# A change to a kernel

A Trainium2 kernel in Tile for eight cores. Each change is traced through the code before it is run; then its result is given, and at the end why.

## The inputs

From the reference program:

~~~python
D_MODEL = 1024
BATCH = 1
SEQ = 512
DEPTH = 1
GDN_HEADS = 8
GDN_HEAD_DIM = 128
GDN_WIDTH = GDN_HEADS * GDN_HEAD_DIM
CONV_WIDTH = 4
GDN_CHUNK = 64
FOX_HEADS = 16
FOX_HEAD_DIM = 64
FOX_WIDTH = FOX_HEADS * FOX_HEAD_DIM
FOX_BLOCK = 128
D_FF = -(-8 * D_MODEL // (3 * 256)) * 256
EPS = 1e-6
IN_SPLITS = (
    GDN_WIDTH, GDN_WIDTH, GDN_WIDTH,
    GDN_WIDTH,
    GDN_HEADS, GDN_HEADS,
    FOX_WIDTH, FOX_WIDTH, FOX_WIDTH,
    FOX_HEADS,
    FOX_WIDTH,
    D_MODEL, D_MODEL,
)
D_IN = sum(IN_SPLITS)
kernel_name = "hybrid_gdn_fox_gated_merge"
_drawn_inputs = setup_float32
def setup_float32(seed: int = 0) -> dict:
    key = jax.random.key(0)
    ks = jax.random.split(key, 20)
    f32 = jnp.float32
    def dense(k, fan_in, fan_out):
        return jax.random.normal(k, (DEPTH, fan_in, fan_out), f32) * fan_in ** -0.5
    def gain(k, n):
        return 1.0 + 0.02 * jax.random.normal(k, (DEPTH, n), f32)
    x = jax.random.normal(ks[0], (BATCH, SEQ, D_MODEL), f32)
    dt = jnp.exp(jax.random.uniform(ks[5], (DEPTH, GDN_HEADS), f32,
                                    minval=np.log(1e-3), maxval=np.log(1e-1)))
    return {
        "x": x,
        "norm_mix_w": gain(ks[1], D_MODEL),
        "w_in": dense(ks[2], D_MODEL, D_IN),
        "conv_w": jax.random.normal(ks[3], (DEPTH, CONV_WIDTH, 3 * GDN_WIDTH), f32) * CONV_WIDTH ** -0.5,
        "a_log": jnp.log(jax.random.uniform(ks[4], (DEPTH, GDN_HEADS), f32, minval=1.0, maxval=16.0)),
        "dt_bias": dt + jnp.log(-jnp.expm1(-dt)),
        "gdn_norm_w": gain(ks[6], GDN_HEAD_DIM),
        "fox_f_bias": jax.random.uniform(ks[7], (DEPTH, FOX_HEADS), f32, minval=1.0, maxval=4.0),
        "w_branch_a": dense(ks[8], GDN_WIDTH, D_MODEL),
        "w_branch_b": dense(ks[9], FOX_WIDTH, D_MODEL),
        "w_out": dense(ks[10], D_MODEL, D_MODEL),
        "norm_ffn_w": gain(ks[11], D_MODEL),
        "w_gate": dense(ks[12], D_MODEL, D_FF),
        "w_up": dense(ks[13], D_MODEL, D_FF),
        "w_down": dense(ks[14], D_FF, D_MODEL),
        "norm_final_w": 1.0 + 0.02 * jax.random.normal(ks[15], (D_MODEL,), f32),
    }
def setup_float32(seed=0):
    import zlib
    import numpy as np
    out = dict(_drawn_inputs(seed))
    spreads = {}
    factors = {'norm_mix_w': 4.354, 'gdn_norm_w': 8.0, 'norm_ffn_w': 13.378, 'norm_final_w': 8.189}
    for name, (base, spread) in spreads.items():
        noise = np.random.default_rng([zlib.crc32(name.encode()), seed]).standard_normal(out[name].shape)
        drawn = base * np.exp(spread * noise) if base else spread * noise
        out[name] = __import__('jax').numpy.asarray(drawn.astype(out[name].dtype))
    for name, factor in factors.items():
        out[name] = (out[name] * factor).astype(out[name].dtype)
    return out
def setup_inputs():
    return {k: jnp.asarray(v).astype(jnp.bfloat16) for k, v in setup_float32(0).items()}
~~~

## The kernel

This version passes the check below. Parts that the changes do not touch are left out, as marked.

~~~python
import numpy as np
import ml_dtypes
from concourse import mybir, bass
AF = mybir.ActivationFunctionType
OP = mybir.AluOpType
BF = mybir.dt.bfloat16
F32 = mybir.dt.float32
AX = ("core_a", "core_b", "hbm")
GRP = [list(range(8))]
def input_shard_spec():
    return {
        "w_gate": (None, None, AX),
        "w_up": (None, None, AX),
        "w_down": (None, AX, None),
        "a_log": (None, AX),
        "dt_bias": (None, AX),
        "fox_f_bias": (None, AX),
    }
def _consts():
    i = np.arange(128)
    ident = np.eye(128)
    triu = (i[:, None] <= i[None, :]).astype(np.float32)
    sl = (i[:, None] > i[None, :]).astype(np.float32)
    cm = np.where(i[None, :] > i[:, None], -1e30, 0.0)
    masks = []
    for b in (1, 2, 4, 8, 16, 32, 64):
        j, c = i[:, None], i[None, :]
        m = (j // (2 * b) == c // (2 * b)) & ((c // b) % 2 == 1) & ((j // b) % 2 == 0)
        masks.append(m.astype(np.float32))
    big = np.stack([triu, sl, cm] + masks, 1).reshape(128, -1)
    return ident.astype(ml_dtypes.bfloat16), big.astype(ml_dtypes.bfloat16)
def kernel(tc, ins, outs):
    nc = tc.nc
    x = ins["x"][0]
    out = outs[0][0]
    w = ins["w_in"][0]
    V, A, PE, G = nc.vector, nc.scalar, nc.tensor, nc.gpsimd
    c_id, c_big = _consts()
    t_id = nc.inline_tensor(c_id, name="c_id")
    t_big = nc.inline_tensor(c_big, name="c_big")
    pid = nc.sync.partition_id()
    def mm(o, l, r, start, stop, tr=False):
        return PE.matmul(o, l, r, start=start, stop=stop, skip_group_check=True, is_transpose=tr or None)
    def act(o, i, f, **k):
        return A.activation(o, i, f, **k)
    def table(name):
        A.preload_act_table_set(name)
    NLE, EXP = "natural_log_exp_and_others", "exp_and_others"
    ET = mybir.EngineType
    with tc.sbuf_pool(name="sb", bufs=1) as sb, tc.psum_pool(name="ps", bufs=1) as ps, \
            tc.manual_schedule(engines={ET.PE, ET.Activation, nc.vector.engine, nc.sync.engine}):
        def T(shape, dt, name, tag=None, bufs=None):
            tag = tag or SHARE.get(name)
            if tag is None:
                return sb.tile(shape, dt, name=name)
            return sb.tile(shape, dt, name=name, tag=tag, bufs=bufs or 1)
        SHARE = {}
        for tag, names in (
                ("xt1", "rb0"), ("xt2", "rb1"),
                ("w_k", "dn00"), ("w_v", "dn01"), ("w_q", "dn10"), ("w_z", "dn11"),
                ("w_fq", "rd00"), ("w_fk", "rd01"), ("w_fv", "rd10"), ("w_fo", "rd11"),
                ("cb0", "junk1 HT00"), ("cb1", "junk3 HT01"), ("kq", "junk0"), ("uw", "junk2"),
                ("L3", "fw10"), ("L4", "fw11"), ("L5", "rso0"), ("L6", "rso1"), ("xt3", "HT11"), ("th_k", "thz"), ("th_v", "tho"), ("egb", "sq_q"),
                ("L0", "gu01"), ("L1", "gu10"), ("L2", "gu12"),
                ("diag", "eg"), ("pad_k", "pkb"), ("pad_v", "eb"), ("pad_q", "ea"), ("PT", "fall0"), ("wb", "fall1"), ("xt0", "HT10")):
            for n in [tag] + names.split():
                SHARE[n] = tag
        _n = [0]
        def _nm(a):
            _n[0] += 1
            return f"{a}{_n[0]}"
        def P(tag, shape, dt=F32):
            _n[0] += 1
            return ps.tile(shape, dt, name=f"{tag}{_n[0]}", tag=tag, bufs={"tu": 2, "w": 1, "y": 2, "x": 3}[tag])
        zero = T([128, 512], BF, "zero")
        V.memset(zero[:], 0.0)
        eps = T([128, 2], F32, "eps")
        V.memset(eps[:, 0:1], 1e-6)
        V.memset(eps[:, 1:2], 5.12e-10)
        ones = T([128, 128], BF, "ones")
        V.memset(ones[:], 1.0)
        ones1k = T([128, 128], BF, "ones1k")
        V.memset(ones1k[:], 1.0 / 1024)
        ones128 = T([128, 128], BF, "ones128")
        V.memset(ones128[:], 1.0 / 128)
        half4 = T([128, 4], F32, "half4")
        V.memset(half4[:], -0.5)
        sgn = T([128, 4, 4], F32, "sgn")
        V.memset(sgn[:], -1.0)
        V.memset(sgn[:, :, 0:1], 1.0)
        coef = T([128, 4], F32, "coef")
        V.memset(coef[:], -1.0)
        cwr = T([128, 128], BF, "cwr")
        nfr = T([128, 128], BF, "nfr")
        nrow = T([128, 128], BF, "nrow")
        bias4 = T([128, 4], BF, "bias4")
        V.memset(bias4[:], 0.0)
        warm = P("w", [128, 512])
        def keep_warm(n):
            for _ in range(n):
                mm(warm[:], zero[:, 0:128], zero[:], True, True)
        table(NLE)
        xt = [T([128, 1024], BF, f"xt{i}") for i in range(4)]
        ident = T([128, 128], BF, "ident")
        big = T([128, 10, 128], BF, "big")
        alog = T([128, 1], BF, "alog")
        w4 = T([128, 8, 4], BF, "w4")
        nc.scalar.dma_start(out=nrow[0:8, :], in_=ins["norm_mix_w"][0].rearrange("(k p) -> k p", p=128))
        gpid = nc.gpsimd.partition_id()
        for c in (1, 2, 0):
            nc.gpsimd.dma_start(out=cwr[4 * c:4 * c + 4, :], in_=ins["conv_w"][0][:, bass.ds(gpid * 128 + 1024 * c, 128)])
        nc.gpsimd.dma_start(out=alog[:], in_=ins["a_log"][0:1, 0:1].partition_broadcast(128))
        nc.gpsimd.dma_start(out=nfr[0:8, :], in_=ins["norm_ffn_w"][0].rearrange("(k p) -> k p", p=128))
        nc.gpsimd.dma_start(out=nfr[8:16, :], in_=ins["norm_final_w"].rearrange("(k p) -> k p", p=128))
        nc.gpsimd.dma_start(out=nfr[16:17, :], in_=ins["gdn_norm_w"][0:1, :])
        nc.gpsimd.dma_start(out=bias4[:, 0:1], in_=ins["dt_bias"][0:1, 0:1].partition_broadcast(128))
        nc.gpsimd.dma_start(out=bias4[:, 2:4], in_=ins["fox_f_bias"][0:1, 0:2].partition_broadcast(128))
        for i in range(2):
            nc.sync.dma_start(out=xt[i][:], in_=x[i * 128:(i + 1) * 128, :])
# ... lines 120 to 123 left out
        def load_w(name, off):
            t = T([128, 8, 128], BF, "w_" + name)
            nc.sync.dma_start(out=t[:], in_=w[:, bass.ds(pid * 128 + off, 128)].rearrange("(k p) c -> p k c", p=128))
            ws[name] = t
        load_w("k", 1024)
        load_w("fk", 5136)
        nc.sync.dma_start(out=w4[:, :, 0:1], in_=w[:, bass.ds(pid + 4096, 1)].rearrange("(k p) c -> p k c", p=128))
        nc.sync.dma_start(out=w4[:, :, 1:2], in_=w[:, bass.ds(pid + 4104, 1)].rearrange("(k p) c -> p k c", p=128))
# ... lines 132 to 134 left out
        load_w("q", 0)
        load_w("fq", 4112)
        load_w("z", 3072)
        load_w("fv", 6160)
        load_w("fo", 7200)
        xm = T([128, 1024], BF, "xm")
        V.memset(xm[64:128, :], 0.0)
# ... lines 142 to 150 left out
        TRIU, SL, CM = big[:, 0, :], big[:, 1, :], big[:, 2, :]
        MASK = [big[:, 3 + i, :] for i in range(7)]
# ... lines 153 to 159 left out
        cols = T([128, 40], F32, "cols")
        nmw, cwc, nfw, nlw, gnw = cols[:, 0:8], cols[:, 8:20], cols[:, 20:28], cols[:, 28:36], cols[:, 36:37]
        pcl = P("tu", [128, 40])
        mm(pcl[:, 0:8], nrow[0:8, :], ident[0:8, 0:8], True, True)
        def flat(t):
            return t[:].rearrange("p a b -> p (a b)")
        def bcol(c, k, n=128):
            return c.unsqueeze(2).to_broadcast([128, k, n])
        pkh = [P("y", [128, 2, 128]) for _ in range(2)]
        def k_tile(i):
            for k in range(8):
                mm(pkh[i // 2][:, i % 2, :], ws["k"][:, k, :], xnT[i][:, k, :], i % 2 == 0 and k == 0, k == 7)
        dgs = []
        def x_scale(i):
            junk = T([128, 1024], BF, f"junk{i}")
            if i < 2:
                act(junk[:, 0:512], xt[i][:, 0:512], AF.Square, accum_out=ssx[:, i:i + 1])
                V.tensor_tensor_reduce(junk[:, 512:1024], xt[i][:, 512:1024], xt[i][:, 512:1024], 1.0 / 1024, 1e-6, OP.mult, OP.add, accum_out=ssv[:, i:i + 1])
            else:
                act(junk[:], xt[i][:], AF.Square, accum_out=ssx[:, i:i + 1])
            act(lnx[:, i:i + 1], ssx[:, i:i + 1], AF.Ln, scale=1.0 / 1024, bias=ssv[:, i:i + 1] if i < 2 else eps[:, 0:1])
            act(rsx[:, i:i + 1], lnx[:, i:i + 1], AF.Exp, scale=-0.5)
        def x_diag(i):
            dg = T([128, 128], BF, f"dg{i}", "dg", 2)
            V.tensor_scalar(dg[:], ident[:], rsx[:, i:i + 1], None, OP.mult)
            dgs.append(dg)
        def x_tr(i):
            pts = [P("x" if i % 2 == 0 else "tu", [128, 4, 128]) for _ in range(2)]
            for hh in range(2):
                for k in range(4):
                    mm(pts[hh][:, k, :], xt[i][:, (4 * hh + k) * 128:(4 * hh + k + 1) * 128], dgs[i][:], k == 0, True)
            return pts
        def x_ev(i, pts, hh, on_act):
            if on_act:
                for k in range(4):
                    act(xnT[i][:, 4 * hh + k, :], pts[hh][:, k, :], AF.Copy, scale=nmw[:, 4 * hh + k:4 * hh + k + 1])
            else:
                V.tensor_tensor(xnT[i][:, 4 * hh:4 * hh + 4, :], pts[hh][:], bcol(nmw[:, 4 * hh:4 * hh + 4], 4), OP.mult)
        pads = {}
        for name in ("k", "v", "q"):
            pads[name] = T([128, 3 + 512], BF, "pad_" + name)
            V.memset(pads[name][:, 0:3], 0.0)
        gt = T([128, 4, 4], F32, "gt")
        beta = T([128, 4], F32, "beta")
        gtri = T([128, 4, 128], BF, "gtri")
        ghl = T([128, 2, 4, 4], BF, "ghl")
        def g_tile(i):
            for k in range(8):
                mm(pg[:, i, :], xnT[i][:, k, :], w4[:, k, :], i == 0 and k == 0, k == 7)
# ... lines 209 to 231 left out
        p3 = x_tr(3)
        A.copy(pads["k"][:, 3:259], flat(pkh[0]))
        pcl2 = P("w", [128, 40])
        mm(pcl2[:, 8:20], cwr[0:12, :], ident[0:12, 0:12], True, True)
        mm(pcl2[:, 20:37], nfr[0:17, :], ident[0:17, 0:17], False, True)
        V.tensor_copy(cols[:, 8:37], pcl2[:, 8:37])
        x_ev(3, p3, 0, False)
        x_ev(3, p3, 1, True)
        V.tensor_scalar(coef[:, 0:1], coef[:, 0:1], -1.0, None, OP.mult)
        pg = P("w", [128, 4, 4])
        k_tile(2)
        diag = T([128, 12, 128], BF, "diag")
        def mkdiag(c):
            G.tensor_tensor(diag[:, 4 * c:4 * c + 4, :], ident[:].unsqueeze(1).to_broadcast([128, 4, 128]),
                            bcol(cwc[:, 4 * c:4 * c + 4], 4), OP.mult)
        mkdiag(1)
        id2 = T([128, 128], BF, "id2")
        G.tensor_scalar(id2[:], ident[:], 2.0, None, OP.mult)
        fq = [T([128, 512], BF, f"fq{h}") for h in range(2)]
        G.memset(fq[0][64:128, :], 0.0)
        G.memset(fq[1][0:64, :], 0.0)
        VV = [T([128, 4, 128], BF, f"V{h}") for h in range(2)]
        G.memset(VV[0][:, :, 64:128], 0.0)
        G.memset(VV[1][:, :, 0:64], 0.0)
        hgw = T([128, 1], F32, "hgw")
        hnfw = T([128, 8], F32, "hnfw")
        em2 = T([128, 32, 2], F32, "em2")
        emask = T([128, 32], F32, "emask")
        idq = ident[:].rearrange("p (t q) -> p t q", q=4)
        cqq = T([128, 128], BF, "cqq")
        G.memset(cqq[:], 1.28e-4)
        def proj_chunks(name, p, swap=False):
            for i in range(4):
                for k in range(8):
                    l, r = (xnT[i][:, k, :], ws[name][:, k, :]) if swap else (ws[name][:, k, :], xnT[i][:, k, :])
                    mm(p[:, i, :], l, r, i == 0 and k == 0, k == 7)
                if i < 3:
                    yield 0.55
        c2 = {}
        cb = [T([128, 512], F32, f"cb{h}") for h in range(2)]
        cdram = tc.dram_tile([8, 128], F32, name="cdram")
        dT = T([128, 4, 128], BF, "dT")
        ecol = T([128, 3, 4], F32, "ecol")
        sk = T([128, 4], F32, "sk")
        r2 = T([128, 4], F32, "r2")
        nbr2 = T([128, 4], F32, "nbr2")
        rk = T([128, 4], F32, "rk")
        lt = T([128, 4, 128], BF, "lt")
        Uf = []
        q2k = {}
        def gates(mid):
            zt = T([128, 4, 4], F32, "zt")
            na = T([128, 4, 4], F32, "na")
            V.tensor_tensor(zt[:], pg[:], bias4[:].unsqueeze(1).to_broadcast([128, 4, 4]), OP.add)
            V.scalar_tensor_tensor(flat(na), flat(zt), -1.0, flat(zt), OP.mult, OP.min)
            act(na[:], na[:], AF.Exp)
            act(na[:], na[:], AF.Ln, bias=1.0)
            V.tensor_tensor(zt[:], zt[:], sgn[:], OP.mult)
            V.scalar_tensor_tensor(flat(zt), flat(zt), 0.0, flat(na), OP.max, OP.add)
            V.tensor_tensor(gt[:], zt[:], coef[:].unsqueeze(1).to_broadcast([128, 4, 4]), OP.mult)
            table(EXP)
            act(beta[:], gt[:, :, 1], AF.Exp)
            G.tensor_copy(ghl[:, 0, :, :], gt[:].rearrange("p n j -> p j n"))
            G.tensor_tensor(ghl[:, 1, :, :], gt[:].rearrange("p n j -> p j n"), ghl[:, 0, :, :], OP.subtract)
            mkdiag(2)
            mkdiag(0)
            G.tensor_scalar(hgw[:], gnw, 0.5, None, OP.mult)
            G.tensor_scalar(hnfw[:], nfw, 0.5, None, OP.mult)
            G.tensor_tensor(em2[:], idq[:, :, 0:2], idq[:, :, 2:4], OP.add)
            G.tensor_tensor(emask[:], em2[:, :, 0], em2[:, :, 1], OP.add)
            mid()
            V.tensor_tensor(gtri[:], TRIU.unsqueeze(1).to_broadcast([128, 4, 128]), bcol(gt[:, :, 0], 4), OP.mult)
        def load_gu(t, nm):
            for h in range(2):
                nc.sync.dma_start(out=t[:, 4 * h:4 * h + 4, 0:352], in_=ins[nm][0][512 * h:512 * h + 512, :].rearrange("(k p) c -> p k c", p=128))
        def gdn():
            k2 = T([128, 4, 128], BF, "c2_k")
            sqk = T([128, 4, 128], BF, "sqk")
            c2["k"] = k2
            th = T([128, 512], BF, "th_k")
            pad = pads["k"]
            for i in range(4):
                g_tile(i)
            k_tile(3)
            gates(lambda: V.tensor_copy(pad[:, 259:515], flat(pkh[1])))
            pcs = []
            def kconv(h):
                pc = P("tu", [128, 2, 128])
                for j in range(4):
                    mm(flat(pc), diag[:, 4 + j, :], pad[:, 256 * h + j:256 * h + j + 256], j == 0, j == 3)
                pcs.append(pc)
            kconv(0)
            yield 0.3
            kconv(1)
            yield 0.6
            pd = P("w", [128, 4, 128])
            mm(pd[:], SL, gtri[:], True, True)
            yield 0.4
            for h in range(2):
                act(th[:, 256 * h:256 * h + 256], flat(pcs[h]), AF.Tanh, scale=0.5)
            act(dT[:], pd[:], AF.Exp)
            for h in range(2):
                sl = slice(256 * h, 256 * h + 256)
                V.scalar_tensor_tensor(flat(k2)[:, sl], th[:, sl], 1.0, flat(pcs[h]), OP.add, OP.mult)
                V.tensor_tensor(flat(sqk)[:, sl], flat(k2)[:, sl], flat(k2)[:, sl], OP.mult)
            pcol = P("y", [128, 5, 4])
            for i in range(2):
                g0, gf = ghl[:, i, 0, :], ghl[:, i, 2:4, :]
                mm(pcol[:, 0, :], TRIU, g0, i == 0, i == 1)
                mm(pcol[:, 1, :], SL, g0, False, i == 1)
                mm(pcol[:, 2, :], ones[:], g0, False, i == 1)
                mm(pcol[:, 3:5, :], TRIU, gf, False, False)
                for s in (1, 2, 3):
                    mm(pcol[:, 3:5, s:4], ones[:], gf[:, :, 0:4 - s], False, i == 1 and s == 3)
            act(ecol[:], pcol[:, 0:3, :], AF.Exp)
            negc = T([128, 8], F32, "negc")
            act(negc[:].rearrange("p (h n) -> p h n", h=2), pcol[:, 3:5, :], AF.Copy, scale=-1.0)
            nc.sync.dma_start(out=cdram[:].rearrange("m p -> p m"), in_=negc[:], allow_slow_non_contiguous=True)
            for h in range(2):
                nc.sync.dma_start(out=cb[h][:], in_=cdram[4 * h:4 * h + 4, :].rearrange("(o m) p -> o (m p)", o=1).partition_broadcast(128))
            load_w("ma", 8224)
            load_w("mb", 9248)
            for h in range(2):
                nc.sync.dma_start(out=xm[32 * h:32 * h + 32, :], in_=x[bass.ds(pid * 32 + 256 * h, 32), :])
            for t, nm in ((wb, "w_branch_b"), (wa, "w_branch_a"), (wo, "w_out")):
                for k in range(8):
# ... lines 358 to 364 left out
            for n in range(4):
                mm(pG[:, n, :], k2[:, n, :], k2[:, n, :], n == 0, True)
            V.tensor_scalar(sk[:], pss[:], 4e-6, None, OP.add)
            V.reciprocal(r2[:], sk[:])
            V.scalar_tensor_tensor(nbr2[:], r2[:], -1.0, beta[:], OP.mult, OP.mult)
            G.tensor_tensor(rk[:], sk[:], half4[:], OP.pow)
            yield 0.6
            L = [None] + [T([128, 4, 128], BF, f"L{lv}") for lv in range(1, 7)]
            TUs = [[T([128, 4, 128], BF, f"tu{g}_{i}") for i in range(2)] for g in range(2)]
            idb = ident[:].unsqueeze(1).to_broadcast([128, 2, 128])
            for g in range(2):
                gs = slice(2 * g, 2 * g + 2)
                for n in (2 * g, 2 * g + 1):
                    V.scalar_tensor_tensor(lt[:, n, :], pG[:, n, :], nbr2[:, n:n + 1], dT[:, n, :], OP.mult, OP.mult)
                U1 = TUs[g][0][:, 2:4, :]
                V.tensor_tensor(U1, lt[:, gs, :], MASK[0].unsqueeze(1).to_broadcast([128, 2, 128]), OP.mult)
                V.tensor_tensor(U1, U1, idb, OP.add)
                for lv in (1, 2):
                    V.tensor_tensor(L[lv][:, gs, :], lt[:, gs, :], MASK[lv].unsqueeze(1).to_broadcast([128, 2, 128]), OP.mult)
            yield 2.2
            for lv in range(3, 7):
                G.tensor_tensor(L[lv][:], lt[:], MASK[lv].unsqueeze(1).to_broadcast([128, 4, 128]), OP.mult)
            TU = [P("tu", [128, 4, 128]) for _ in range(2)]
            for g in range(2):
                for c in range(2):
                    mm(TU[g][:, c, :], TUs[g][0][:, 2 + c, :], ident[:], c == 0, False)
                mm(TU[g][:, 2:4, :], ident[:], TUs[g][0][:, 2:4, :], False, False)
                (A.copy if g == 0 else V.tensor_copy)(TUs[g][0][:, 0:2, :], TU[g][:, 0:2, :])
                yield FILL
            for lv in range(1, 7):
                last = lv == 6
                Ys = [None, None]
                def ystage(g):
                    cur = TUs[g][(lv - 1) % 2]
                    pY = P("y", [128, 2, 128])
                    for c in range(2):
                        mm(pY[:, c, :], L[lv][:, 2 * g + c, :], cur[:, c, :], c == 0, True)
                    Y = T([128, 2, 128], BF, f"Y{lv}_{g}", f"Y{g}", 2)
                    (V.tensor_copy if g == 0 else A.copy)(Y[:], pY[:])
                    Ys[g] = Y
                def tstage(g):
                    cur, nxt, Y = TUs[g][(lv - 1) % 2], TUs[g][lv % 2], Ys[g]
                    for c in range(2):
                        if not last:
                            mm(TU[g][:, c, :], cur[:, 2 + c, :], Y[:, c, :], False, True)
                        mm(TU[g][:, 2 + c, :], Y[:, c, :], cur[:, 2 + c, :], False, True)
                    o = 2 if last else 0
                    (A.copy if g == 0 else V.tensor_copy)(nxt[:, o:4, :], TU[g][:, o:4, :])
                for st in (ystage, tstage):
                    for g in range(2):
                        st(g)
                        yield FILL
            Uf.extend(TUs[n // 2][0][:, 2 + n % 2, :] for n in range(4))
        FILL = 0.8
        hrinv = T([128, 4], F32, "hrinv")
        br = T([128, 4], F32, "br")
        esr = T([128, 4], F32, "esr")
        egb = T([128, 4, 128], BF, "egb")
        qe = T([128, 4, 128], BF, "qe")
        vk = T([128, 4, 2, 128], BF, "vk")
        kq = T([128, 4, 2, 128], BF, "kq")
        dTm = T([128, 4, 128], BF, "dTm")
        sq_q = T([128, 512], BF, "sq_q")
        zz = T([128, 512], BF, "zz")
        live = {}
        done = set()
        def proj(name, swap=False):
            def g():
                p = live[name] = P("x", [128, 4, 128])
                yield from proj_chunks(name, p, swap)
                yield 0.55
            return g
        def pad_ev(name):
            return lambda: A.copy(pads[name][:, 3:], flat(live[name]))
        def conv(s, name):
            def g():
                pc = live["c" + name] = P("x", [128, 512])
                for j in range(4):
                    mm(pc[:], diag[:, s * 4 + j, :], pads[name][:, j:j + 512], j == 0, j == 3)
                yield 1.05
            return g
        def conv_ev(name):
            th = T([128, 512], BF, "th_" + name)
            def s1():
                act(th[:], live["c" + name][:], AF.Tanh, scale=0.5)
            def s2():
                o = c2[name] = T([128, 4, 128], BF, "c2_" + name)
                V.scalar_tensor_tensor(flat(o), th[:], 1.0, live["c" + name][:], OP.add, OP.mult)
            return s1, s2
        def trans(nm):
            def g():
                p = live["t" + nm] = P("w", [128, 4, 128], BF)
                for n in range(4):
                    mm(p[:, n, :], c2[nm][:, n, :], ident[:], True, True, tr=True)
                yield 0.27
            return g
        def pk_ev():
            V.scalar_tensor_tensor(hrinv[:], sk[:], 0.5, rk[:], OP.mult, OP.mult)
            V.tensor_tensor(br[:], beta[:], rk[:], OP.mult)
            V.tensor_tensor(esr[:], ecol[:, 1, :], rk[:], OP.mult)
            G.tensor_tensor(dTm[:], dT[:], TRIU.unsqueeze(1).to_broadcast([128, 4, 128]), OP.mult)
            V.tensor_tensor(vk[:, :, 1, :], live["tk"][:], bcol(ecol[:, 0, :], 4), OP.mult)
        def pk_ev2():
            V.tensor_tensor(kq[:, :, 0, :], live["tk"][:], bcol(esr[:], 4), OP.mult)
        def pv_ev():
            V.tensor_tensor(vk[:, :, 0, :], live["tv"][:], bcol(hrinv[:], 4), OP.mult)
            done.add("v")
        def pe():
            p = live["e"] = P("w", [128, 4, 128])
            mm(p[:], ones[:], gtri[:], True, True)
            yield 0.27
        def pe_ev():
            act(egb[:], live["e"][:], AF.Exp)
            G.tensor_tensor(qe[:], c2["q"][:], egb[:], OP.mult)
            G.tensor_tensor(sq_q[:], flat(c2["q"]), flat(c2["q"]), OP.mult)
            done.add("e")
        def pqk():
            p = live["qk"] = P("w", [128, 4, 128])
            for n in range(4):
                mm(p[:, n, :], c2["k"][:, n, :], c2["q"][:, n, :], n == 0, True)
            yield 0.27
        def pqk_ev(ns):
            def f():
                for n in ns:
                    V.scalar_tensor_tensor(kq[:, n, 1, :], live["qk"][:, n, :], rk[:, n:n + 1], dTm[:, n, :], OP.mult, OP.mult)
                if 3 in ns:
                    done.add("qk")
            return f
        fkT = T([128, 512], BF, "fkT")
        def fk_ev():
            A.copy(fkT[:], flat(live["fk"]))
        def fq_ev():
            p = live["fq"]
            act(fq[0][0:64, :], flat(p)[0:64], AF.Copy, scale=0.125)
            act(fq[1][64:128, :], flat(p)[64:128], AF.Copy, scale=0.125)
        def fv_ev():
            p = live["fv"]
            for h in range(2):
                A.copy(VV[h][:, :, 64 * h:64 * h + 64], p[:, :, 64 * h:64 * h + 64])
        def z_ev():
            live["thz"] = T([128, 512], BF, "thz")
            act(live["thz"][:], flat(live["z"]), AF.Tanh, scale=0.5)
        def z_ev2():
            V.scalar_tensor_tensor(zz[:], live["thz"][:], 1.0, flat(live["z"]), OP.add, OP.mult)
            done.add("z")
        def fo_ev():
            tho = live["tho"] = T([128, 512], BF, "tho")
            act(tho[:], flat(live["fo"]), AF.Tanh, scale=0.5)
        pkb = T([128, 8, 64], BF, "pkb")
        pkm = T([128, 8, 2, 64], BF, "pkm")
        pka = T([128, 8, 64], BF, "pka")
        def m_ev(i, name):
            def f():
                act(pkm[:, :, i, :].rearrange("p s (h f) -> p h s f", h=2), flat(live[name]).rearrange("p (h s f) -> p h s f", h=2, s=8), AF.Tanh, scale=0.5)
            return f
        def pipe(items):
            pend = []
            def step():
                for e in list(pend):
                    e.pop(0)()
                    if not e:
                        pend.remove(e)
            def run(it):
                g, *evs = it
                inner = evs.pop() if isinstance(evs[-1], dict) else {}
                for i, c in enumerate(g()):
                    step()
                    yield c
                    if i in inner:
                        yield from run(inner[i])
                pend.append(evs)
            for it in items:
                yield from run(it)
                if it is items[-1]:
                    while pend:
                        step()
# ... lines 541 to 543 left out
        PT = T([128, 2, 4, 512], BF, "PT")
        pms = {}
        def fS(n):
            W = 128 * (n + 1)
            def g():
                if W <= 256:
                    st = P("x", [128, 2, 256])
                for h in range(2):
                    s = st[:, h, :] if W <= 256 else P("x", [128, 512])[:]
                    live["s", h] = s
                    mm(s[:, 0:W], fq[h][:, n * 128:n * 128 + 128], fkT[:, 0:W], h == 0 or W > 256, False)
                    mm(s[:, n * 128:W], ident[:], CM, False, True)
                yield 0.3 + 0.135 * n
            sos = {}
            def s1():
                for h in range(2):
                    s = live["s", h]
                    so = sos[h] = T([128, 512], F32, f"so{h}{n}", "so", 2)
                    V.tensor_tensor_reduce(so[:, 0:W], s[:, 0:W], cb[h][:, 0:W], -1.0, 1e30, OP.add, OP.min, accum_out=nmx[:, h, n:n + 1])
            def s2():
                for h in range(2):
                    Pm = pms[h, n] = T([128, 512], BF, f"P{h}{n}", "Pm", 4)
                    act(Pm[:, 0:W], sos[h][:, 0:W], AF.Exp, scale=-1.0, bias=nmx[:, h, n:n + 1], accum_out=sm[:, h, n:n + 1])
            def s3():
                for h in range(2):
                    V.reciprocal(rsm[:, h, n:n + 1], sm[:, h, n:n + 1])
                    V.tensor_scalar(pms[h, n][:, 0:W], pms[h, n][:, 0:W], rsm[:, h, n:n + 1], 0.5, OP.mult, OP.mult)
                done.add(("P", n))
            return (g, s1, s2, s3) if n < 1 else (g, s1, s2, lambda: None, s3)
        def fP(n):
            W = 128 * (n + 1)
            def g():
                assert ("P", n) in done
                pp = live["pp", n] = P("w", [128, 2, 4, 128], BF)
                for h in range(2):
                    for m in range(n + 1):
                        mm(pp[:, h, m, :], pms[h, n][:, m * 128:m * 128 + 128], ident[:], True, True, tr=True)
                yield 0.14 * (n + 1)
            def ev():
                A.copy(PT[:, :, 0:n + 1, n * 128:n * 128 + 128], live["pp", n][:, :, 0:n + 1, :])
            return g, ev
        def fV(half):
            q0 = 256 * half
            def g():
# ... lines 588 to 594 left out
                V.scalar_tensor_tensor(pkb[:, :, 32 * half:32 * half + 32], live["tho"][:, q0:q0 + 256].rearrange("p (s f) -> p s f", s=8), 1.0,
                                       pob[:].rearrange("p (s f) -> p s f", s=8), OP.add, OP.mult)
                if half:
                    bcast(live["cc"], 0, eb[:], pkb[:], "a2a")
                yield 0.4 + 0.4 * half
            return g
        uw = T([128, 4, 2, 128], BF, "uw")
        at = T([128, 4, 128], BF, "at")
        ct = T([128, 4, 128], BF, "ct")
        S = [None] + [T([128, 128], BF, f"S{i}") for i in (1, 2, 3)]
        oa = [pka[:, :, 32 * h:32 * h + 32] for h in range(2)]
        def gdn_uw(half):
            yield from gate("v")
            n0 = 2 * half
            for c in range(2):
                pu = P(("tu", "y")[half], [128, 2, 128])
                mm(pu[:], Uf[n0 + c], vk[:, n0 + c, :, :], True, True)
                if c == 0:
                    V.tensor_scalar(uw[:, n0 + c, :, :], pu[:], br[:, n0 + c:n0 + c + 1], None, OP.mult)
                else:
                    act(uw[:, n0 + 1, :, :], pu[:], AF.Copy, scale=br[:, n0 + 1:n0 + 2])
            if half:
                m_ev(1, "mb")()
                bcast(live["cc"], 1, fl2(em), fl2(pkm), "a2a")
                table(NLE)
            yield 0.3
        def gate(*names):
            while not all(n in done for n in names):
                yield 0.5
        tails = {}
        def gdn_tail_a():
# ... lines 626 to 639 left out
            def cts():
                V.tensor_tensor(ct[:, 1:3, :], qe[:, 1:3, :], pac[:, :, 1, :], OP.subtract)
                V.tensor_tensor(ct[:, 3, :], qe[:, 3, :], pac3[:], OP.subtract)
# ... lines 643 to 647 left out
            def out(h):
                lo = 256 * h
                act(sq_o[h][:], flat(poa[h]), AF.Square)
                V.scalar_tensor_tensor(og[h][:], flat(poa[h]), hgw[:], zz[:, lo:lo + 256], OP.mult, OP.mult)
                tails[h] = sq_o[h], og[h]
            for n in (1, 2):
                mm(pS[:, n, :], at[:, n, :], S[n][:], False, True)
                (V.tensor_copy if n == 1 else A.copy)(S[n + 1][:], pS[:, n, :])
                if n == 1:
                    cts()
# ... lines 658 to 665 left out
            def ln(half):
                prs = P("x", [128, 256])
                mm(prs[:], cqq[:], sq_q[:, 256 * half:256 * half + 256], True, False)
                mm(prs[:], ones128[:], tails[half][0][:], False, True)
                act(rso[half][:], prs[:], AF.Ln, bias=eps[:, 1:2])
            def fin(half):
                act(rsb[half][:], rso[half][:], AF.Exp, scale=-0.5)
                V.tensor_tensor(oa[half], tails[half][1][:].rearrange("p (s f) -> p s f", s=8), rsb[half][:].rearrange("p (s f) -> p s f", s=8), OP.mult)
# ... lines 674 to 678 left out
        def drain(*gens):
            gens = list(gens)
            while gens:
                for g in list(gens):
                    try:
                        next(g)
                    except StopIteration:
                        gens.remove(g)
        def seq(*gens):
            for g in gens:
                yield from g
        def par(*gens):
            gens = list(gens)
            while gens:
                for g in list(gens):
                    try:
                        yield next(g)
                    except StopIteration:
                        gens.remove(g)
        def weave(main, fill):
            t = 0.0
            for dt_ in main:
                t += dt_
                while t > 0:
                    c = next(fill, None)
                    if c is None:
                        t = 0.0
                        break
                    t -= c
# ... lines 708 to 710 left out
        HT = [[T([128, 8, 128], BF, f"HT{h}{b}") for b in range(2)] for h in range(2)]
        rb = [T([128, 8, 32], F32, f"rb{h}") for h in range(2)]
        h1 = [T([128, 8, 32], BF, f"h1{h}") for h in range(2)]
        def bcast(cc, i, dst, src, kind):
            kw = {"rearrange": "R p S f -> S p R f"} if kind == "a2a" else {"repeat": "R p f -> S p R f"}
            inc = cc.remote_dma_broadcast_einops(dst, src, remote_sem=cc.sems[i], **kw)
            cc.wait_inc(cc.sems[i], inc, acquire=[dst])
        def ymm(p, W_, r, start):
            for mt in range(8):
                for k in range(8):
                    mm(p[:, mt, :], W_[:, k, mt * 128:mt * 128 + 128], r(k), start and mt == 0 and k == 0, k == 7)
                if mt % 2:
                    yield 0.4
        yt = {}
        def ystart(cc):
            yt["p0"] = p0 = [P("tu", [128, 4, 32]) for _ in range(2)]
            for mt in range(8):
                mm(p0[mt // 4][:, mt % 4, :], xm[:, mt * 128:mt * 128 + 128], id2[:, 0:32], mt % 4 == 0, False)
            yt["b"] = pyb = P("x", [128, 8, 64])
            yield from ymm(pyb, wb, lambda k: eb[:, k, :], True)
        def yphase(cc):
# ... lines 732 to 737 left out
            yb2 = T([128, 8, 64], BF, "yb2")
            V.scalar_tensor_tensor(yb2[:], em[:, :, 1, :], 1.0, pyb[:], OP.add, OP.mult)
            pya = [P("y", [128, 4, 64]) for _ in range(2)]
            ya2 = T([128, 8, 64], BF, "ya2")
            y2 = T([128, 8, 64], BF, "y2")
            for b in range(2):
# ... lines 744 to 746 left out
                kb = slice(4 * b, 4 * b + 4)
                V.scalar_tensor_tensor(ya2[:, kb, :], em[:, kb, 0, :], 1.0, pya[b][:], OP.add, OP.mult)
                V.tensor_tensor(y2[:, kb, :], ya2[:, kb, :], yb2[:, kb, :], OP.add)
                yield 1.1
            h1w = [T([128, 8, 32], BF, f"h1w{h}") for h in range(2)]
            sqh = [T([128, 8, 32], BF, f"sqh{h}") for h in range(2)]
            rh = [T([128, 32], F32, f"rh{h}") for h in range(2)]
            def stats(h):
                prh = P("x", [128, 32])
                for mt in range(8):
                    mm(prh[:], ones1k[:], sqh[h][:, mt, :], mt == 0, mt == 7)
                act(rh[h][:], prh[:], AF.Ln, bias=eps[:, 0:1])
                act(rh[h][:], rh[h][:], AF.Exp, scale=-0.5)
                bcast(cc, 5 + 3 * h, rb[h][:], rh[h][:], "ag")
            def wo_mm(h, b, mts):
                for mt in mts:
                    for k in range(4 * b, 4 * b + 4):
                        mm(php[h](mt), wo[:, k, mt * 128:mt * 128 + 128], y2[:, k, 32 * h:32 * h + 32], False, k == 7)
# ... lines 765 to 782 left out
        def keep_warm_y(n):
            wt = P("x", [128, 512])
            for _ in range(n):
                mm(wt[:], zero[:, 0:128], zero[:], True, True)
        aT = {}
        def ffn_f(half, f):
# ... lines 789 to 791 left out
            for p, W_ in ((pg, wg), (pu, wu)):
# ... lines 793 to 796 left out
                if p is pg:
# ... lines 798 to 804 left out
                    V.tensor_tensor(g2[:], g[:], rbf, OP.mult)
                    V.scalar_tensor_tensor(gr[:], tg[:], 1.0, g2[:], OP.add, OP.mult)
                    yield 0.5
            af = T([128, 256], BF, f"a{half}{f}")
# ... lines 809 to 815 left out
        def down1(cc, s0):
            for tp in range(2):
                dn = T([128, 8, 8, 16], BF, f"dn1{tp}")
                p = [P("x", [128, 4, 128]) for _ in range(2)]
                def part(b, fs):
                    for f in fs:
                        r = aT[1, f][:].rearrange("p (s t) -> p s t", s=8)[:, :, 16 * tp:16 * tp + 16]
                        for m in range(4):
                            mt = 4 * b + m
                            mm(p[b][:, m, :], wd[:, f, mt * 128:mt * 128 + 128], r, f == 0 and m == 0, f == 2)
                def evac(b):
                    o = dn[:, :, 4 * b:4 * b + 4, :].rearrange("p s m t -> p m s t")
                    i = p[b][:].rearrange("p m (s t) -> p m s t", s=8)
                    if b == 0:
                        V.tensor_scalar(o, i, 0.5, None, OP.mult)
                    else:
                        act(o, i, AF.Copy, scale=0.5)
                part(0, (0, 1))
# ... lines 834 to 840 left out
        def down(half, cc, s0):
            for j in range(2):
                dn = T([128, 8, 4, 32], BF, f"dn{half}{j}")
                for qq in range(2):
# ... lines 845 to 851 left out
                    if qq == 0:
                        V.tensor_scalar(o, i, 0.5, None, OP.mult)
                    else:
                        act(o, i, AF.Copy, scale=0.5)
                    yield 0.8
                bcast(cc, s0 + j, rd[half][j][:], dn[:].rearrange("p s q t -> p s (q t)"), "a2a")
        nlb = nlw.rearrange("p (q j) -> p j q", j=2)
        def col_rms(sq, n, tag, rf):
            prf = P(tag, [4 * n, n])
            for i, a in enumerate(sq):
                mm(prf[:], ones1k[:, 0:4 * n], a, i == 0, i == len(sq) - 1)
            pick = T([4 * n, n], F32, _nm("pick"))
            V.tensor_tensor_reduce(pick[:], prf[:], emask[0:4 * n, 0:n], 1.0, 0.0, OP.mult, OP.add, accum_out=rf[:])
            act(rf[:], rf[:], AF.Ln, bias=eps[0:4 * n, 0:1])
            act(rf[:], rf[:], AF.Exp, scale=-0.5)
        def final0(cc, s0):
# ... lines 868 to 871 left out
            h1j = h1[0][:].rearrange("p (q j) f -> p j q f", j=2)
            G.tensor_tensor(a4[:], rd[0][0][:, 0:4, :], rd[0][0][:, 4:8, :], OP.add)
            G.tensor_tensor(a4[:, 0:2, :], a4[:, 0:2, :], a4[:, 2:4, :], OP.add)
            G.tensor_tensor(rs[:].rearrange("p q t -> p (q t)"), a4[:, 0, :], a4[:, 1, :], OP.add)
            G.tensor_tensor(rs[:], rs[:], h1j[:, 0, :, :], OP.add)
            G.tensor_tensor(fw1[:, 0, :, :].rearrange("p t q -> p q t"), rs[:], bcol(nlb[:, 0, :], 4, 32), OP.mult)
            yield 1.0
            fn = P("w", [128, 4, 32])
            mm(fn[:], ident[:], h1j[:, 1, :, :], True, False)
            for R in range(8):
                mm(fn[:], ident[:], rd[0][1][:, R, :], False, R == 7)
            yield 0.5
            act(sqf[:, 0, :, :], rs[:], AF.Square)
            act(sqf[:, 1, :, :], fn[:], AF.Square)
            V.tensor_tensor(fw1[:, 1, :, :].rearrange("p t q -> p q t"), fn[:], bcol(nlb[:, 1, :], 4, 32), OP.mult)
            yield 1.0
            rf = T([128, 1], F32, "rf0")
            col_rms([sqf[:, j, q, :] for j in range(2) for q in range(4)], 32, "w", rf)
            pf = P("y", [128, 2, 128], BF)
            for j in range(2):
                mm(pf[:, j, :], fw1[:, j, :, :].rearrange("p t q -> p (t q)"), ident[:], True, True, tr=True)
            yield 0.5
            fo_ = T([128, 256], BF, "fo_0")
            V.tensor_scalar(fo_[:], pf[:].rearrange("p j f -> p (j f)"), rf[:], None, OP.mult)
            for b in range(2):
                bcast(cc, s0 + b, fall[0][64 * b:64 * b + 64], fo_[64 * b:64 * b + 64, :], "ag")
                yield 0.1
        def final1(cc, s0):
            sc = {}
            def red(tp):
                fn = P(("w", "y")[tp], [128, 8, 16])
                mm(fn[:], ident[:], h1[1][:, :, 16 * tp:16 * tp + 16], True, False)
                for R in range(8):
                    mm(fn[:], ident[:], rd[1][tp][:, R, :], False, R == 7)
                sqf = T([128, 8, 16], BF, f"sqf1{tp}")
                act(sqf[:], fn[:], AF.Square)
                fw1 = T([128, 2, 16, 4], BF, f"fw11{tp}")
                V.tensor_tensor(fw1[:].rearrange("p j t q -> p q j t"), fn[:].rearrange("p (q j) t -> p q j t", j=2),
                                nlw.rearrange("p (q j) -> p q j", j=2).unsqueeze(3).to_broadcast([128, 4, 2, 16]), OP.mult)
                sc[tp] = sqf, fw1
            def norm(tp):
                sqf, fw1 = sc[tp]
                rf = T([64, 1], F32, f"rf1{tp}")
                col_rms([sqf[:, mt, :] for mt in range(8)], 16, "tu", rf)
                pf = P("x", [64, 2, 128], BF)
                for j in range(2):
                    mm(pf[:, j, :], fw1[:, j, :, :].rearrange("p t q -> p (t q)"), ident[:], True, True, tr=True)
                fo_ = T([64, 256], BF, f"fo_1{tp}")
                V.tensor_scalar(fo_[:], pf[:].rearrange("p j f -> p (j f)"), rf[:], None, OP.mult)
                bcast(cc, s0 + tp, fall[1][tp], fo_[:], "ag")
            red(0)
            norm(0)
            red(1)
            norm(1)
            o0 = out[0:256, :].rearrange("(r u t) (q f) -> u (t q) r f", u=2, t=16, q=4)
            o = out[256:512, :].rearrange("(r u t) (q f) -> u (t q) r f", u=2, t=16, q=4)
            for b in range(2):
                nc.sync.dma_start(out=o0[b], in_=fall[0][64 * b:64 * b + 64])
            for b in range(2):
                nc.sync.dma_start(out=o[b], in_=fall[1][b])
        fill = pipe([(proj("fk"), fk_ev), (proj("v"), pad_ev("v")), (trans("k"), pk_ev, pk_ev2), (proj("q"), pad_ev("q")), (conv(2, "v"), *conv_ev("v")),
                     (proj("fq"), fq_ev), (conv(0, "q"), *conv_ev("q")), fS(0), (proj("z"), z_ev, z_ev2), (trans("v"), pv_ev), fS(1),
                     (proj("fo"), fo_ev, {1: fP(0), 3: (pqk, pqk_ev((0, 1)), pqk_ev((2, 3)))}), fS(2),
                     (proj("ma"), m_ev(0, "ma"), {1: fP(1)}), fS(3),
                     (proj("fv", True), fv_ev, {0: fP(2), 3: (pe, pe_ev)}), (proj("mb"), lambda: None, {2: fP(3)})])
        weave(gdn(), fill)
        drain(fill)
        fl2 = lambda t: t[:].rearrange("p a b c -> p a (b c)")
        with tc.collective(replica_groups=GRP, sems=9, shared_outs=[eb[:], fl2(em), ea[:]] + [t[:] for t in HT[0] + HT[1] + rb]) as cc:
            live["cc"] = cc
            ys = ystart(cc)
            ta, tb = gdn_tail_a(), gdn_tail_b()
            drain(gdn_uw(0))
            drain(gdn_uw(1))
            drain(fV(0)())
            next(ta)
            fv = fV(1)()
            next(fv)
            next(ta)
            next(fv)
            next(ta)
            drain(fv)
            drain(ta)
            next(tb)
            drain(tb)
            drain(ys)
            bcast(cc, 2, ea[:], pka[:], "a2a")
            scw = T([1, 2], BF, "scw")
            nc.sync.dma_start(out=scw[:, 0:1], in_=ea[0:1, 7, 0:1])
            load_gu(wu, "w_up")
            yp = yphase(cc)
            for t in yp:
                if t == 0.1:
                    break
            nc.sync.dma_start(out=scw[:].bitcast(F32), in_=rb[0][0:1, 7, 0:1])
            for f in range(3):
                n = 128 if f < 2 else 96
                nc.sync.dma_start(out=wd[0:n, f, :], in_=ins["w_down"][0][f * 128:f * 128 + n, :])
            f00 = ffn_f(0, 0)
            next(f00)
            next(f00)
            drain(yp)
        table(EXP)
        with tc.collective(replica_groups=GRP, sems=8,
                           shared_outs=[t[:] for t in rd[0] + rd[1]] + [fall[0]] + fall[1]) as cc:
            drain(seq(f00, ffn_f(0, 1), ffn_f(0, 2)))
            f10 = ffn_f(1, 0)
            for _ in range(4):
                next(f10)
            weave(down(0, cc, 0), f10)
            fl = final0(cc, 4)
            next(fl)
            drain(seq(f10, ffn_f(1, 1)))
            f12 = ffn_f(1, 2)
            next(f12)
            next(fl)
            next(f12)
            next(f12)
            next(fl)
            drain(f12)
            table(NLE)
            d1 = down1(cc, 2)
            next(d1)
            next(d1)
# ... lines 996 to 1001 left out
~~~

## The check

Each version is built for the chip and then run in the instruction-level simulator with its race detector on. The run must end, and the outputs must be finite and agree with the reference within bounds. A version can fail by a data race, a semaphore race, a deadlock, NaN or inf, wrong values, a read of memory that it has not written, or a refusal by the build. The simulator fills memory that was never written with NaN and refuses most reads of bytes that still belong to an earlier tile. Tile gives a tile its slot at its first write; tiles of one tag take their slots in the order in which the code first writes them, while other ready work may be reordered; a deadlock over slots is found when the kernel is built. The race detector takes semaphore waits and drains, with what follows from them, as order. Queue order serves between TensorE's matmuls and transposes, except in the row-tile case below; on another engine it does not order a compute instruction's write after an earlier compute instruction's read, whatever the distance. It also counts as data races, when nothing orders them, two engines on one PSUM bank and 32-partition quadrant, reads included; two matmuls from different row tiles of one tiling mode into one bank and quadrant; and two Pool instructions in which different Q7 cores both read or both write the same 16 partitions, the cores being counted from each operand's start partition. A wait on an engine's compute instruction covers its earlier compute instructions. Most reads of SBUF or PSUM bytes last written under another tensor's name are refused, padding included.

## Change 1, to the kernel above

~~~diff
--- before.py
+++ after.py
@@ -56,7 +56,7 @@
             return sb.tile(shape, dt, name=name, tag=tag, bufs=bufs or 1)
         SHARE = {}
         for tag, names in (
-                ("xt1", "rb0"), ("xt2", "rb1"),
+                ("xt1", "cvt rb0"), ("xt2", "cvq rb1"),
                 ("w_k", "dn00"), ("w_v", "dn01"), ("w_q", "dn10"), ("w_z", "dn11"),
                 ("w_fq", "rd00"), ("w_fk", "rd01"), ("w_fv", "rd10"), ("w_fo", "rd11"),
                 ("cb0", "junk1 HT00"), ("cb1", "junk3 HT01"), ("kq", "junk0"), ("uw", "junk2"),
@@ -294,7 +294,6 @@
             G.tensor_copy(ghl[:, 0, :, :], gt[:].rearrange("p n j -> p j n"))
             G.tensor_tensor(ghl[:, 1, :, :], gt[:].rearrange("p n j -> p j n"), ghl[:, 0, :, :], OP.subtract)
             mkdiag(2)
-            mkdiag(0)
             G.tensor_scalar(hgw[:], gnw, 0.5, None, OP.mult)
             G.tensor_scalar(hnfw[:], nfw, 0.5, None, OP.mult)
             G.tensor_tensor(em2[:], idq[:, :, 0:2], idq[:, :, 2:4], OP.add)
@@ -443,6 +442,18 @@
                     mm(pc[:], diag[:, s * 4 + j, :], pads[name][:, j:j + 512], j == 0, j == 3)
                 yield 1.05
             return g
+        cvq = T([128, 512], F32, "cvq")
+        cvt = T([128, 512], F32, "cvt")
+        def q_ev():
+            pad_ev("q")()
+            for j in range(4):
+                o = cvq if j == 0 else cvt
+                G.tensor_tensor(o[:], pads["q"][:, j:j + 512], cwc[:, j:j + 1].to_broadcast([128, 512]), OP.mult)
+                if j:
+                    G.tensor_tensor(cvq[:], cvq[:], cvt[:], OP.add)
+            live["cq"] = cvq
+        def nothing():
+            return iter(())
         def conv_ev(name):
             th = T([128, 512], BF, "th_" + name)
             def s1():
@@ -929,10 +940,10 @@
                 nc.sync.dma_start(out=o0[b], in_=fall[0][64 * b:64 * b + 64])
             for b in range(2):
                 nc.sync.dma_start(out=o[b], in_=fall[1][b])
-        fill = pipe([(proj("fk"), fk_ev), (proj("v"), pad_ev("v")), (trans("k"), pk_ev, pk_ev2), (proj("q"), pad_ev("q")), (conv(2, "v"), *conv_ev("v")),
-                     (proj("fq"), fq_ev), (conv(0, "q"), *conv_ev("q")), fS(0), (proj("z"), z_ev, z_ev2), (trans("v"), pv_ev), fS(1),
-                     (proj("fo"), fo_ev, {1: fP(0), 3: (pqk, pqk_ev((0, 1)), pqk_ev((2, 3)))}), fS(2),
-                     (proj("ma"), m_ev(0, "ma"), {1: fP(1)}), fS(3),
+        fill = pipe([(proj("fk"), fk_ev), (proj("v"), pad_ev("v")), (trans("k"), pk_ev, pk_ev2), (proj("q"), q_ev),
+                     (proj("fq"), fq_ev), (conv(2, "v"), *conv_ev("v")), fS(0), (proj("z"), z_ev, z_ev2), (trans("v"), pv_ev), fS(1),
+                     (proj("fo"), fo_ev, {1: fP(0)}), (nothing, *conv_ev("q")), fS(2),
+                     (proj("ma"), m_ev(0, "ma"), {1: fP(1), 3: (pqk, pqk_ev((0, 1)), pqk_ev((2, 3)))}), fS(3),
                      (proj("fv", True), fv_ev, {0: fP(2), 3: (pe, pe_ev)}), (proj("mb"), lambda: None, {2: fP(3)})])
         weave(gdn(), fill)
         drain(fill)
~~~

### Trace

1. The diff, hunk by hunk.
 - `SHARE`: `cvt` joins tag `xt1` between `xt1` and `rb0`; `cvq` joins tag `xt2` between `xt2` and `rb1`. One slot each.
 - `gates`: `mkdiag(0)` goes, so `diag[:, 0:4, :]` is no longer written.
 - New tiles `cvq`, `cvt` ([128,512] F32) and `q_ev`: the ACT evacuation of the q projection, then four Pool multiplies and three Pool adds; `live["cq"] = cvq`. `nothing` is an empty generator.
 - `fill`: `conv(0,"q")` goes, `conv(2,"v")` moves behind `proj("fq")`, the q tanh and multiply hang on `nothing` after `proj("fo")`, and `pqk` moves from chunk 3 of `fo` to chunk 3 of `ma`. PSUM tags `x` and `w` see a new order.

2. Slots of tags `xt1` and `xt2`. `xt1` is 1024 bf16 = 2048 bytes per partition; `cvt` is 512 fp32 = 2048 bytes; `rb0` is 8*32*4 = 1024 bytes. The slots do not grow. First-write order is `xt1` (DMA), `cvt` (at j=1), `rb0` (remote write). `xt1` is last read by printed `act`, `tensor_tensor_reduce` and `x_tr` code, whose results feed `xnT`, and `proj("q")` needs `xnT`. Could a remote write to `rb1` hit `cvq` while it is in use? `rb` enters through `shared_outs` of the first collective, which opens after `drain(fill)`; the last `cvq` read is traced in `ma`. The tile release depends on that reader, and the slot order agrees with the trace order. No cycle.

3. Is `diag[:, 0:4]` still read? The printed readers are `kconv`, with `diag[:, 4 + j, :]` (4..7), and `conv(2,"v")`, with 8..11. `conv(0, ...)` has no caller left. `mkdiag(1)` and `mkdiag(2)` write exactly 4..11. No printed line writes the tag partner `eg`, and nothing in the change alters that.

4. The arithmetic. The rows of `cwr` are `4*c..4*c+3` for block c, with c=0 the q block at column offset `1024*0`. The transposing matmul places them in `cols[:, 8:20]`, so `cwc[:, j:j+1]` is tap j of q for this core's channel p. The removed product was sum over j of diag(cw[4*0+j]) times `pads["q"][:, j:j+512]`; the new code forms the same sum per channel. By hand: j=0, `cvq = pad[0:512]*w0`; j=1, `cvt = pad[1:513]*w1`, then `cvq += cvt`; j=3, columns 3..514 of a 515-column pad, in bounds. All is fp32, so it rounds less than the bf16 `diag`.

5. Who writes these bytes first? `pads["q"][:, 0:3]` comes from the V memset, `3:515` from `A.copy(pads[name][:, 3:], ...)`. `cvq` is wholly written at j=0 and `cvt` at each j>=1 before its add. Nothing unwritten is read.

6. Legality. Pool operands are `pads["q"]` in SBUF, `cols` in SBUF and the two new SBUF tiles; no PSUM, which the Trainium skill forbids to GpSimd. A bf16 offset of j elements is 2j bytes, meeting the element alignment in the skill's SBUF page. The broadcast is a zero step in the free dimension, as in `mkdiag`. In `conv_ev("q")`, the ACT reads fp32 SBUF, and the V instruction has `th` and `cvq` in SBUF, both from partition 0, so the different-quadrant hang does not apply.

7. Pool against Pool. Neighbours are multiply (writes `cvt`), add (reads `cvt`, rewrites `cvq`), multiply (rewrites `cvt`). The GPSIMD page says consecutive Pool instructions are no barrier between Q7 cores. Every operand here starts at partition 0 over 128 partitions, so core k always touches its own 16k..16k+15. Remaining read-after-write and write-after-read edges are on tile accesses, which Tile tracks and gives semaphores. Cross-engine edges ACT to Pool (`pads`) and Pool to ACT and V (`cvq`) are ordinary tile dependencies too.

8. Does the emptied item upset `pipe`? `evs` is `[s1, s2]`, the last is not a dict, `iter(())` gives no chunk, and `pend.append(evs)` follows. At that moment `pend` holds `[fo_ev]` and `[s1, s2]`. The `fS(2)` yield runs `fo_ev` and the q tanh; `ma` chunk 0 runs the q `s2`, setting `c2["q"]`, and `fS(2)` s1. `q_ev` itself ran at `fq` chunk 0, so `live["cq"]` exists. `pqk` starts after `ma` chunk 3 and `pe_ev` runs at `mb` chunk 0: both later than `c2["q"]`.

9. Do the asserts and early reads hold? `fq_ev` runs at the yield of `conv v`, ahead of `fS(0)`. `conv v` s1 runs at the `fS(0)` yield and s2 at `z` chunk 0, ahead of `trans("v")`. `fS(0)` s1..s3 take `z` chunks 0..2, so ("P",0) is done for `fP(0)`. `fS(1)`: s1, s2 at `fo` chunks 0, 1, the lambda in `fP(0)`, s3 at chunk 2; `fP(1)` in `ma` finds it. `fS(2)`: s1, s2 at `ma` chunks 0, 1, lambda in `fP(1)`, s3 at chunk 2; `fP(2)` in `fv` finds it. All asserts pass.

10. PSUM `x`, three slots. Order: fk, v, q, fq, cv, S0, z, S1, fo, S2a, S2b, ma, S3a, S3b, fv, mb. Each tile must follow the traced readers of the one three back: cv needs `pad_ev("v")` (at `trans k`); S0 needs `q_ev`'s copy (`fq` chunk 0); S1 needs `cv` s2 (`z` chunk 0); S2a needs `z_ev2` (`fS(1)` yield); S2b needs S1's s1 (`fo` chunk 0); ma needs `fo_ev` (`fS(2)` yield); S3a and S3b need S2's s1 (`ma` chunk 0); fv needs `m_ev` (`fS(3)` yield). Every one is earlier, so the in-order engines form no cycle.

11. PSUM `w`, one slot. `fP(1)`'s copy is at `ma` chunk 2, before `pqk` after chunk 3. `pqk_ev((0,1))` runs at the `fS(3)` yield, `pqk_ev((2,3))` at `fv` chunk 0, just ahead of the inner `fP(2)`. Closed by that `step()`. `weave` is unchanged up to `proj("q")`, so `pk_ev` still follows the printed writers of `ecol` and `sk`; the `gdn` tags at lines 358 to 364 are left out.

12. Can ACT's tanh wait on Pool while Pool waits on later ACT work? The seven Pool operations need only `pads["q"]`, `cols` and the two old slots, all earlier. Earlier Pool work (`L[lv]`, `dTm`) needs `lt` and `dT`, traced earlier still. Pool slowness costs time only.

13. Weighing. No fault was found. The riskiest new access is `cvq` and `cvt` in slots later written remotely as `rb1` and `rb0`, closed by their last readers being traced before the collective with `rb` in `shared_outs`. Next is the moved `pqk` on the single `w` slot, closed by step 11. The forecast is a pass, with the left-out lines as the residual doubt.

Verdict before the run: it passes the check (chance of passing: 87 in 100).

### Result

The version passed the check.

## Why change 1 passed

A near version read memory that it had not written, or went out of bounds:

~~~text
concourse.bass_interp.WorkerFailure: Worker process crashed during simulation: 1 (exit code 1), 2 (exit code 1), 3 (exit code 1), 4 (exit code 1), 5 (exit code 1), 6 (exit code 1), 7 (exit code 1), 8 (exit code 1)
Worker 1 raised RuntimeError: Attempt to read data for sbuf tensor fq0_336 (id: 65) accessed memory that's partially uninitialized
(The other workers' errors are in this exception's `raised`, and on stderr.)
~~~

From that version to this one:

~~~diff
--- before.py
+++ after.py
@@ -941,6 +941,6 @@
             for b in range(2):
                 nc.sync.dma_start(out=o[b], in_=fall[1][b])
-        fill = pipe([(proj("fk"), fk_ev), (proj("v"), pad_ev("v")), (trans("k"), pk_ev, pk_ev2), (proj("q"), q_ev), (conv(2, "v"), *conv_ev("v")),
-                     (proj("fq"), fq_ev), fS(0), (proj("z"), z_ev, z_ev2), (trans("v"), pv_ev), fS(1),
+        fill = pipe([(proj("fk"), fk_ev), (proj("v"), pad_ev("v")), (trans("k"), pk_ev, pk_ev2), (proj("q"), q_ev),
+                     (proj("fq"), fq_ev), (conv(2, "v"), *conv_ev("v")), fS(0), (proj("z"), z_ev, z_ev2), (trans("v"), pv_ev), fS(1),
                      (proj("fo"), fo_ev, {1: fP(0)}), (nothing, *conv_ev("q")), fS(2),
                      (proj("ma"), m_ev(0, "ma"), {1: fP(1), 3: (pqk, pqk_ev((0, 1)), pqk_ev((2, 3)))}), fS(3),
~~~

The fragile spot is the order of items in `pipe`. In `run`, `for i, c in enumerate(g()):` executes an item's body up to its yield before `step()` runs the pending evacuations. `fS(0)` yields once, after both heads' matmuls, so an evacuation left by the item directly before it is written after those matmuls.

In the near version `(proj("fq"), fq_ev)` stood directly before `fS(0)`. The matmul on `fq[h][:, n * 128:n * 128 + 128]` therefore came before `fq_ev`. Of `fq[0]` only `G.memset(fq[0][64:128, :], 0.0)` was in place and partitions 0 to 63 were unwritten. That fits the message's "partially uninitialized" on `fq0_336`.

Here `(conv(2, "v"), *conv_ev("v"))` stands between the two. Its single yield runs `step()`, which pops `fq_ev`, so both halves of `fq` are written before `fS(0)`. In the kernel before the change, `conv(0, "q")` held that place; the edit removed it, so a replacement was needed.

The empty `nothing` cannot serve as such a spacer: it yields no chunk and calls no `step()`. Here `fS(2)` and `ma` supply the steps for q. The deciding rule comes from the code; the message confirms the read. No chip run is shown.

The trace in hindsight. The forecast was right. Step 9 decided it: "`fq_ev` runs at the yield of `conv v`, ahead of `fS(0)`" is the exact line on which the near version failed. Step 8 rightly followed `nothing` through `pend`. Step 13 ranked the shared slots as riskiest; the near run points instead at the item order that step 9 closed.

Step 4 ends on a false clause: the new sum does not round less than the bf16 `diag`. `setup_inputs` gives `conv_w` as bf16, so `diag` holds the taps exactly, and the removed matmuls accumulated in fp32 too. The verdict did not rest on it.

Step 10 listed most of the `x` reuses; the four it skipped within its own order also hold: fq after `fk_ev`, z after `fq_ev`, fo after S0's `s1`, mb after S3a's `s1`.

Step 2 relied partly on left-out code for `xt2`'s load and on the builder's slot release before remote writes. The simulator pass settles these for the simulator; the chip is not run.

To carry over. When items of this `pipe` are reordered or removed, check that between a producer's generator and the next generator that reads its evacuated tile there is at least one yield for each evacuation stage up to the one that writes the tile, since `step()` runs after the reader's first instructions are traced, and an empty generator provides none.
